# A change to a kernel

A Trainium2 kernel in Tile. Each change is traced through the code before it is run; then its result is given, and at the end why.

## The inputs

From the reference program:

~~~python
D_MODEL = 1024
BATCH = 1
SEQ = 512
DEPTH = 1
HEAD_DIM = 64
MEM_LEN = 256
GRID_W = 64
NA_HEADS = D_MODEL // (2 * HEAD_DIM)
NA_WIN_ROWS = 8
NA_WIN_COLS = 16
DIL_PAIRS = ((128, 1), (512, 4), (2048, 16))
DIL_GROUPS = len(DIL_PAIRS)
DIL_HEADS_PER_GROUP = D_MODEL // (4 * HEAD_DIM)
DIL_HEADS = DIL_GROUPS * DIL_HEADS_PER_GROUP
DIL_BLOCK = 128
MEM_HEADS = 4
T5_BUCKETS = 32
T5_MAX_DIST = 1024
N_GROUPS = 4
EXPERTS_PER_GROUP = 8
N_EXPERTS = N_GROUPS * EXPERTS_PER_GROUP
TOP_K = 2
D_EXPERT = D_MODEL // 2
MOE_BLOCK = 256
EPS = 1e-6
NEG_INF = -1e30
NA_W = NA_HEADS * HEAD_DIM
DIL_W = DIL_HEADS * HEAD_DIM
DIL_OUT_W = DIL_HEADS_PER_GROUP * HEAD_DIM
MEM_W = MEM_HEADS * HEAD_DIM
IN_COLS = 3 * NA_W + 3 * DIL_W + MEM_W
MIX_W = NA_W + DIL_OUT_W + MEM_W
IN_SPLITS = (NA_W, 2 * NA_W, 3 * NA_W, 3 * NA_W + DIL_W, 3 * NA_W + 2 * DIL_W, 3 * NA_W + 3 * DIL_W)
kernel_name = 'hybrid_natten_dilated_memory_hmoe_encoder'
_drawn_inputs = setup_inputs
def setup_inputs(seed: int = 0) -> dict:
    key = jax.random.key(seed)
    ks = jax.random.split(key, 18)
    f32 = jnp.float32
    def nrm(k, shape, sc):
        return jax.random.normal(k, shape, f32) * sc
    L = DEPTH
    return {
        'x': nrm(ks[0], (BATCH, SEQ, D_MODEL), 1.0),
        'mem': nrm(ks[1], (BATCH, MEM_LEN, D_MODEL), 1.0),
        'g_mix': 1.0 + nrm(ks[2], (L, D_MODEL), 0.02),
        'w_in': nrm(ks[3], (L, D_MODEL, IN_COLS), D_MODEL ** -0.5),
        'qk_gain': 1.0 + nrm(ks[4], (L, 3, 2, HEAD_DIM), 0.02),
        'na_rpb': nrm(ks[5], (L, NA_HEADS, 2 * NA_WIN_ROWS - 1, 2 * NA_WIN_COLS - 1), 0.1),
        't5_table': nrm(ks[6], (T5_BUCKETS, DIL_HEADS), 0.1),
        'g_mem': 1.0 + nrm(ks[7], (L, D_MODEL), 0.02),
        'w_mem_kv': nrm(ks[8], (L, D_MODEL, 2 * MEM_W), D_MODEL ** -0.5),
        'w_out': nrm(ks[9], (L, MIX_W, D_MODEL), MIX_W ** -0.5),
        'g_ffn': 1.0 + nrm(ks[10], (L, D_MODEL), 0.02),
        'w_r1': nrm(ks[11], (L, D_MODEL, N_GROUPS), D_MODEL ** -0.5),
        'b_r1': nrm(ks[12], (L, N_GROUPS), 0.01),
        'w_r2': nrm(ks[13], (L, D_MODEL, N_EXPERTS), D_MODEL ** -0.5),
        'b_r2': nrm(ks[14], (L, N_EXPERTS), 0.01),
        'w1': nrm(ks[15], (L, N_EXPERTS, D_MODEL, D_EXPERT), D_MODEL ** -0.5),
        'w3': nrm(ks[16], (L, N_EXPERTS, D_MODEL, D_EXPERT), D_MODEL ** -0.5),
        'w2': nrm(ks[17], (L, N_EXPERTS, D_EXPERT, D_MODEL), D_EXPERT ** -0.5),
    }
def setup_inputs(seed=0):
    import zlib
    import numpy as np
    out = dict(_drawn_inputs(seed))
    spreads = {}
    factors = {'g_mix': 3.76,
     'qk_gain': 4.464,
     'na_rpb': 2.933,
     't5_table': 3.163,
     'g_mem': 8.0,
     'b_r1': 23.648,
     'b_r2': 31.448,
     'g_ffn': 8.0}
    for name, (base, spread) in spreads.items():
        noise = np.random.default_rng([zlib.crc32(name.encode()), seed]).standard_normal(out[name].shape)
        drawn = base * np.exp(spread * noise) if base else spread * noise
        out[name] = jnp.asarray(drawn.astype(out[name].dtype))
    for name, factor in factors.items():
        out[name] = (out[name] * factor).astype(out[name].dtype)
    return out
~~~

## The kernel

This version passes the check below. Parts that the changes do not touch are left out, as marked.

~~~python
import math
from contextlib import ExitStack
import numpy as np
import concourse.bass as bass
import concourse.tile as tile
from concourse import mybir
from concourse.act_sets import SETS
from concourse.masks import make_identity
from concourse._compat import with_exitstack
F32 = mybir.dt.float32
F32R = mybir.dt.float32r
BF16 = mybir.dt.bfloat16
# ... lines 13 to 19 left out
P = 128
S = 512
D = 1024
KT = D // P
# ... lines 24 to 37 left out
def tile_encoder(ctx: ExitStack, tc, x, mem, g_mix, g_mem, g_ffk, w_in, w_kv, w_out, gains,
                 na_tab, dil_tab, w_r, b_r, w1, w3, w2, out):
    nc = tc.nc
    V = nc.vector
# ... lines 42 to 52 left out
    gx = cst.tile([P, KT], F32, name="gx")
    gm = cst.tile([P, KT], F32, name="gm")
    gfk = cst.tile([P, 2, KT], F32, name="gfk")
# ... lines 56 to 72 left out
    r2 = att_stack.enter_context(tc.tile_pool(name="r2", bufs=1, side="right"))
    wr = r2.tile([P, KT, 36], F32, name="wr")
    br = r2.tile([P, 36], F32, name="br")
    ps_stack = ExitStack()
    ps = ps_stack.enter_context(tc.tile_pool(name="ps", bufs=1, space=PS))
    def bank(tag, bufs, name):
        return ps.tile([P, 512], F32, name=name, tag=tag, bufs=bufs)
# ... lines 80 to 106 left out
    def phase():
        for g in sorted(active, key=lambda g: urgency.get(g, 5)):
# ... lines 109 to 124 left out
    def rstd_ops(st):
        return [
            ("V", 0.07, lambda: V.tensor_scalar(st[:, 1], st[:, 0], 1.0 / D, EPS, op0=ALU.mult, op1=ALU.add)),
            ("A", 0.1, lambda: nc.scalar.activation(st[:, 2], st[:, 1], AF.Ln)),
            ("A", 0.1, lambda: nc.scalar.activation(st[:, 2], st[:, 2], AF.Exp, scale=-0.5)),
            ("V", 0.07, lambda: V.tensor_mul(st[:, 3], st[:, 2], st[:, 2])),
            ("V", 0.07, lambda: V.tensor_mul(st[:, 3], st[:, 3], st[:, 1])),
            ("V", 0.07, lambda: V.tensor_scalar(st[:, 3], st[:, 3], -0.5, 1.5, op0=ALU.mult, op1=ALU.add)),
            ("V", 0.07, lambda: V.tensor_mul(st[:, 3], st[:, 3], st[:, 2])),
# ... lines 134 to 142 left out
    slots = [2 * NW - (8 * NG + 16) % (2 * NW)]
# ... lines 144 to 150 left out
    def halves(src, dst, eng=None):
        nc.scalar.activation(dst[0], src, AF.Copy)
# ... lines 153 to 155 left out
    class Group:
# ... lines 157 to 163 left out
        def load(self, parts=1):
            self.raw = granule("g", "wc").rearrange("p a (b c) -> p (a b) c", c=2 * P)
            src = self.src[:, self.col:self.col + 2 * P].rearrange("(k p) c -> p k c", p=P)
            for i in range(0, KT, KT // parts):
                ks = slice(i, i + KT // parts)
# ... lines 169 to 179 left out
        def products(self, a):
            if not self.dims:
                p = bank("pj", 2, "pj")
                for n, tok in enumerate(self.tokens(a)):
                    for k in range(KT):
                        amid.pop((a, k), lambda: None)()
                        th, tl = self.rows["h"][k][:, tok], self.rows["l"][k][:, tok]
                        o = p[0:th.shape[1], n * 2 * P:(n + 1) * 2 * P]
                        nc.tensor.matmul(o, th, self.hi[k], start=(k == 0), stop=False)
                        nc.tensor.matmul(o, th, self.lo[k], start=False, stop=False)
                        nc.tensor.matmul(o, tl, self.hi[k], start=False, stop=(k == KT - 1))
# ... lines 191 to 194 left out
            for k in range(4 * half, 4 * half + 4):
                h, l = self.hi[k][:, b * P:(b + 1) * P], self.lo[k][:, b * P:(b + 1) * P]
                th, tl = self.rows["h"][k], self.rows["l"][k]
                nc.tensor.matmul(self.p, h, th, start=(k == 0), stop=False)
                nc.tensor.matmul(self.p, h, tl, start=False, stop=False)
                nc.tensor.matmul(self.p, l, th, start=False, stop=(k == KT - 1))
# ... lines 201 to 219 left out
    def qk_post(g, a, p, gi, order, rot, fac, dst):
# ... lines 221 to 223 left out
        sq = r2.tile([P, 2 * P], F32, name="sq", tag="sq", bufs=1)
        raw = r2.tile([P, 4, 64], F32, name="raw", tag="raw", bufs=4)
        w = r2.tile([P, 3, 4], F32, name="rw", tag="rw", bufs=5)
        nc.scalar.activation(sq, p[:, 0:2 * P], AF.Square)
        nc.scalar.activation(raw.rearrange("p h d -> p (h d)"), p[:, 0:2 * P], AF.Copy)
# ... lines 229 to 231 left out
        V.tensor_scalar(w[:, 0], w[:, 0], rr(a), EPS, op0=ALU.mult, op1=ALU.add)
# ... lines 233 to 235 left out
        nc.scalar.activation(w[:, 1], w[:, 1], AF.Exp, scale=-0.5)
# ... lines 237 to 240 left out
        V.tensor_scalar(w[:, 2], w[:, 2], -0.5, 1.5, op0=ALU.mult, op1=ALU.add)
        V.scalar_tensor_tensor(w[:, 2], w[:, 2], r(a), w[:, 1], op0=ALU.mult, op1=ALU.mult)
        V.tensor_tensor(raw, raw, w[:, 2].unsqueeze(2).to_broadcast([P, 4, 64]), op=ALU.mult)
# ... lines 244 to 249 left out
        for hp in range(2):
            for d, s in places(dst[:, hp], q[:, hp * P:(hp + 1) * P], a, order, rot):
                nc.scalar.activation(d, s, AF.Copy, scale=gn[:, gi:gi + 1])
        g.left -= 1
    def v_post(g, a, p, fac, dst):
        yield
        yield 1
        nc.scalar.activation(dst, p[:, 0:2 * P], AF.Copy, scale=fac(a))
        g.left -= 1
    def v_edge(g, p):
        yield
        yield 1
        nc.scalar.activation(box_v["d"][0:64, 0, 0:256], p[0:64, 0:256], AF.Copy, scale=fac[0:64, 0, 0, 0:1])
        nc.scalar.activation(box_v["e"][0:64], p[0:64, 256:512].rearrange("p (h d) -> p h d", h=2), AF.Copy,
                             scale=fac[0:64, 2, 0, 0:1])
        g.left -= 1
    def v_turn(g, b, p, order, fac, dst):
# ... lines 267 to 269 left out
        if order == "cls":
            nc.scalar.activation(vt.rearrange("p (j s) -> p s j", j=4), by_tok(p), AF.Copy)
        else:
            d, s = by_col(vt), by_row(p)
            nc.scalar.activation(d[:, :, 8:64], s[:, :, 0:56], AF.Copy)
            nc.scalar.activation(d[:, :, 0:8], s[:, :, 56:64], AF.Copy)
# ... lines 276 to 283 left out
        V.tensor_tensor(dst, q.rearrange("p (i c) -> p i c", c=P),
                        fac.unsqueeze(2).to_broadcast([P, 4, P]), op=ALU.mult)
# ... lines 286 to 293 left out
    def softmax(lg, bias, lo, hi, pr, st, fill=True):
# ... lines 295 to 315 left out
    def evict_p(q, cs):
        m = len(cs)
        sv = r2.tile([P, 4, P], F32, name="pTs", tag="pT", bufs=2)[:, 0:2 * m].rearrange("p (j c) q -> p j c q", c=m)
# ... lines 319 to 332 left out
    live = [0]
# ... lines 334 to 337 left out
    def ptile(name):
        live[0] += 1
        return r2.tile([P, 2, 256], F32, name=name, tag="pr", bufs=NPR)
    NPR = 4
# ... lines 342 to 347 left out
    def mix_store(k, src, a=None):
# ... lines 349 to 356 left out
        nc.scalar.activation(h, src, AF.Copy)
        V.tensor_sub(l, src, h)
    def unit(g, place, a, qT, kT, ks, bias, lo, hi, v, vready, after, last, then=None):
# ... lines 360 to 362 left out
        pr = ptile("pr")
        st = r2.tile([P, 2, 4], F32, name="st", tag="st", bufs=6)
# ... lines 365 to 428 left out
    def dil_merge(hp, box):
        stt = dil[hp, "st"]
        yield
        cl = r2.tile([P, 4, 2, 2, 2], F32, name="cl", tag="nat", bufs=2)
        nat = r2.tile([P, 4, 2, 2, 2], F32, name="nat", tag="nat", bufs=2)
# ... lines 434 to 452 left out
        w = r2.tile([P, 6, 4, 2], F32, name="mrg", tag="mrg", bufs=2)
# ... lines 454 to 467 left out
        al = r2.tile([P, 4, 4], F32, name="al", tag="al", bufs=1)
# ... lines 469 to 484 left out
        acl = r2.tile([P, 4, 2, 2], F32, name="acl", tag="acl", bufs=2)
        V.tensor_copy(acl.rearrange("p j g h -> p (j g h)"), q[:, 0:16])
        box.append((w, acl))
    def dil_pv(hp, g, i, box, turn_of, vready):
# ... lines 489 to 525 left out
        if i == 3 and g == 1:
            tmp = r3.tile([P, 512], F32, name="dtmp", tag="dtmp", bufs=1)
            nc.scalar.activation(by_tok(tmp).rearrange("p s j -> p j s"), acc.rearrange("p (j s) -> p j s", j=4), AF.Copy)
# ... lines 529 to 542 left out
    mT = {c: [mT2[c][k // 2][:, k % 2, :] for k in range(KT)] for c in "hl"}
# ... lines 544 to 595 left out
    def room():
        return live[0] < NPR
# ... lines 598 to 607 left out
    for hp in range(2):
        dil[hp, "st"] = r2.tile([P, 4, 3, 2, 4], F32, name="dst", tag="dst", bufs=2)
# ... lines 610 to 623 left out
    def na_prefetch(n):
        if n < len(na_order) and n not in nab:
            hp, a = na_order[n]
            lo, hi = NA_KEYS[a]
            if not nab:
                box_v["b"] = rk.tile([P, 2, 2, 256], F32, name="nab", tag="G")
# ... lines 630 to 645 left out
    st = r2.tile([P, 4, 4], F32, name="rst", tag="rst", bufs=2)
    def rows_turn(a):
        q = [bank(f"lg{j}", 1, "rT") if a % 2 else pt("rT") for j in range(2)]
        for k in range(KT):
            nc.tensor.transpose(q[k // 4][:, k % 4 * P:(k % 4 + 1) * P], x_sb[:, a, k * P:(k + 1) * P], ident)
        return q
    def rows_split(a, q, *others):
        others = list(others) + [lambda: None] * 4
        ts = []
        for j in range(2):
            t = r2.tile([P, 2, 256], F32, name="rt", tag="pr", bufs=NPR).rearrange("p a (b c) -> p (a b) c", c=P)
            V.tensor_tensor(t, q[j].rearrange("p (b c) -> p b c", c=P), gx[:, 4 * j:4 * j + 4].unsqueeze(2).to_broadcast([P, 4, P]),
                            op=ALU.mult)
            ts.append(t)
        hl = [[hTg[p][j][:, :, a * P:(a + 1) * P] for p in "hl"] for j in range(2)]
        for j in range(2):
            nc.scalar.activation(hl[j][0], ts[j], AF.Copy)
# ... lines 663 to 666 left out
    def rows_squares(a):
        junk = r2.tile([P, D], BF16, name="junk", tag="pT", bufs=2)
        if a >= 2:
            V.tensor_tensor_reduce(junk, x_sb[:, a], x_sb[:, a], 1.0, 0.0, ALU.mult, ALU.add, st[:, 0, a:a + 1])
# ... lines 671 to 701 left out
    def factor(n):
        V.scalar_tensor_tensor(fac[:, n, 1], fac[:, n, 0], 1.0 / 64, fac[:, n, 0], op0=ALU.mult, op1=ALU.mult)
    mem_sb = granule("m", "mem_sb")
    ms = [[mem_sb[:, 2 * a + f] for f in range(2)] for a in range(2)]
    def mem_rows():
# ... lines 707 to 710 left out
        sm = r2.tile([P, 4, 4], F32, name="rst", tag="rst", bufs=2)
        for a in range(2):
            for f in range(2):
                junk = r2.tile([P, 512], BF16, name="junk", tag="pT", bufs=2)
                nc.scalar.activation(junk, ms[a][f], AF.Square, accum_out=sm[:, 0, 2 * f + a:2 * f + a + 1])
        for k in range(0, KT, 2):
# ... lines 717 to 724 left out
            for j in range(2):
                s = q[:, j * M:(j + 1) * M]
                nc.scalar.activation(mT["h"][k + j], s, AF.Copy, scale=gm[:, k + j:k + j + 1])
                V.scalar_tensor_tensor(mT["l"][k + j], s, gm[:, k + j:k + j + 1], mT["h"][k + j], op0=ALU.mult, op1=ALU.subtract)
            if k == 2:
                V.tensor_add(sm[:, 0, 0:2], sm[:, 0, 0:2], sm[:, 0, 2:4])
                V.tensor_copy(fac[:, 4, 0, 0:2], rstd_end(sm[:, :, 0:2]))
                V.scalar_tensor_tensor(fac[:, 4, 1, 0:2], fac[:, 4, 0, 0:2], 1.0 / 64, fac[:, 4, 0, 0:2], op0=ALU.mult, op1=ALU.mult)
    def consts_late():
# ... lines 734 to 741 left out
        V.tensor_tensor(wr, wr, gfk[:, 1].unsqueeze(2).to_broadcast([P, KT, 36]), op=ALU.mult)
# ... lines 743 to 786 left out
    def load_w(count=1):
        for _ in range(count):
# ... lines 789 to 800 left out
            if w == 1 and pr == NPAIR - 1 and q == 1:
                for k in (0, 2) if h else ():
                    for i in range(2):
                        nc.sync.dma_start(wt[pr, w, q, i][:, k:k + 2], w3[pr + 16 * i].rearrange("(p k) c -> p k c", k=KT)[:, 4 + k:6 + k, :])
            elif w < 2:
                nc.sync.dma_start(t, (w1, w3)[w][e].rearrange("(p k) c -> p k c", k=KT)[:, 4 * q:4 * q + 4, :])
# ... lines 807 to 855 left out
    x1 = xtile("x1")
    for a in range(4):
        nc.scalar.dma_start(x1[:, a], x_rows(x, a))
# ... lines 859 to 868 left out
    lg = r2.tile([P, 4, 36], F32, name="lgt")
# ... lines 870 to 876 left out
    at = small("at", [P, 4, 16])
    nc.gpsimd.iota(iota, pattern=[[1, P]], base=1, channel_multiplier=0, allow_small_or_imprecise_dtypes=True)
    nc.gpsimd.iota(places_, pattern=[[FAR, 2], [1, CAP]], base=1, channel_multiplier=0, allow_small_or_imprecise_dtypes=True)
    nc.gpsimd.iota(eid, pattern=[[1, NE]], base=0, channel_multiplier=0, allow_small_or_imprecise_dtypes=True)
    nc.gpsimd.memset(half[:, 0:16], 0.0)
    nc.gpsimd.memset(half[:, 16:32], FAR / P)
    nc.gpsimd.iota(pos1, pattern=[[P, 4]], base=1, channel_multiplier=1, allow_small_or_imprecise_dtypes=True)
    nc.gpsimd.iota(down, pattern=[[-1, 4]], base=4, channel_multiplier=0, allow_small_or_imprecise_dtypes=True)
    nc.gpsimd.memset(ones, 1.0)
    nc.gpsimd.memset(onef, 1.0)
    V.tensor_scalar(upper, iota, pos1[:, 0:1], None, op0=ALU.is_ge)
    def G_tile():
        return rk.tile([P, 4, 2, P], F32R, name="G", tag="G")
    th, tl, Gs, first_x = [None] * 4, [None] * 4, [], []
    class Task:
        def __init__(self, eng, dur, fn, deps):
            self.block = block[0]
            self.eng, self.dur, self.fn, self.deps, self.users = eng, dur, fn, [d for d in deps if d], []
            for d in self.deps:
                d.users.append(self)
            self.start, self.way = None, None
    tasks, block = [], [0]
    def task(eng, dur, fn, *deps):
        tasks.append(Task(eng, dur, fn, deps))
        return tasks[-1]
    def run_tasks():
        LAT = {"P": 0.15, "V": 0.13, "A": 0.2, "G": 0.15}
        def way(t):
            if t.way is None:
                t.way = t.dur + max([way(u) + (LAT[t.eng] if u.eng == t.eng != "P" else 0.2 if u.eng != t.eng else 0) for u in t.users], default=0)
            return t.way
        free, end, order, left = dict.fromkeys(LAT, 0.0), {}, [], list(tasks)
        for t in tasks:
            way(t)
        while left:
            best = None
            for t in left:
                if all(d in end for d in t.deps):
                    at = max([free[t.eng]] + [end[d] + (0 if d.eng == t.eng == "P" else LAT[d.eng] if d.eng == t.eng else 0.2) for d in t.deps])
                    key = (at, -t.way - LEAD * (3 - t.block))
                    if best is None or key < best[0]:
                        best = (key, t, at)
            _, t, at = best
            t.start, end[t] = at, at + t.dur
            free[t.eng] = at + t.dur
            left.remove(t)
            order.append(t)
        for t in order:
            t.fn()
    wop_order = ((0, 1), (0, 0), (1, 1), (2, 1), (3, 1), (1, 0), (2, 0), (3, 0))
    NF = 3
    FIRST, LISTED = wop_order[:NF], wop_order[NF:]
    LEAD = 1.0
    def route():
        x_done, sq_done, lgt_done, free_lg, tb_done, pt_free, rl_done, mb_done, wop_prev, f_done = {}, {}, {}, {}, {}, [], {}, {}, [], {}
        parts, last_p, x_got = {}, [], {}
        def add_x(a, n, p):
            sl = x1[:, a, n * 512:(n + 1) * 512]
            V.tensor_add(sl, sl, p)
        def square(a, n):
            junk = r3.tile([P, 512], BF16, name="junk", tag="dtmp", bufs=1)
            nc.scalar.activation(junk, x1[:, a, n * 512:(n + 1) * 512], AF.Square, accum_out=sqs[:, a, n:n + 1])
        def rows(a):
            st = {}
            def turn_x(n):
                st["q", n] = bank("pt", NPT, "tTp")
                for k in range(4):
                    c = n * 512 + k * P
                    nc.tensor.transpose(st["q", n][:, k * P:(k + 1) * P], x1[:, a, c:c + P], ident)
            def copy(n):
                if "tT" not in st:
                    st["tT"] = r3.tile([P, 2, 512], F32, name="tT", tag=("qTm", "kvm")[a % 2])
                nc.scalar.activation(st["tT"][:, n], st["q", n], AF.Copy)
            def logits_x(n):
                if n == 1:
                    st["l"] = bank(f"lg{a % 2}", 1, "rl")
                for k in range(4):
                    nc.tensor.matmul(st["l"][:, 0:36], st["tT"][:, n, k * P:(k + 1) * P], wr[:, 4 * n + k, :],
                                     start=(n == 1 and k == 0), stop=(n == 0 and k == 3))
            rl = None
            for n in (1, 0):
# ... lines 958 to 964 stand in the diff
            w = [task("V", 0.07, lambda: V.tensor_add(s[:, 0], sqs[:, a, 0:1], sqs[:, a, 1:2]), sq_done.get((a, 0)), sq_done.get((a, 1)))]
            for eng, dur, f in rstd_ops(s):
                w.append(task(eng, dur, f, w[-1]))
            r_done = w[-1]
            lgt = task("V", 0.17, lambda: V.scalar_tensor_tensor(lg[:, a], st["l"][:, 0:36], r, br, op0=ALU.mult, op1=ALU.add), rl, r_done)
            def high():
                if a < 3:
                    th[a], tl[a] = [qk_tile("th", F32R).rearrange("p a b -> p (a b)") for _ in range(2)]
                else:
                    t = big.tile([P, 4, 512], F32R, name="th3", tag="va")
# ... lines 975 to 991 stand in the diff
            def temp(*shape):
                n = used[0]
                used[0] += math.prod(shape)
                s = slice(n, used[0])
                return lambda: st["scr"][:, s].rearrange("p (k e) -> p k e", k=shape[0]) if len(shape) == 2 else st["scr"][:, s]
            d4, bias, ge, mm, d, fm, ps_, ix = temp(4), temp(4), temp(4), temp(16), temp(NE), temp(NE), temp(2), temp(2)
            C, Cg, best, where = temp(2, 16), temp(2, 16), temp(8), temp(8)
            G4, FL, o, g = lg[:, a, 0:4], lg[:, a, 4:36], O[:, :, a], gt[:, :, a]
            def m(i):
                return mm()[:, i:i + 1]
            def v(dur, fn, *deps):
                return task("V", dur, fn, *deps)
            def first():
                st["scr"] = r2.tile([P, 4, 64], F32, name="scr", tag="raw", bufs=4).rearrange("p h d -> p (h d)")
                V.tensor_reduce(m(0), G4, axis=AX.X, op=ALU.max)
            t0 = v(0.07, first, lgt)
            t = v(0.15, lambda: V.scalar_tensor_tensor(d4(), G4, m(0), down, op0=ALU.is_equal, op1=ALU.mult), t0)
            t = v(0.1, lambda: V.tensor_reduce(m(1), d4(), axis=AX.X, op=ALU.max), t)
            t = v(0.07, lambda: V.tensor_scalar(bias(), d4(), m(1), NEG, op0=ALU.not_equal, op1=ALU.mult), t)
            t = v(0.11, lambda: V.tensor_tensor(fm().rearrange("p (g e) -> p g e", g=4), FL.rearrange("p (g e) -> p g e", g=4),
                                                bias().unsqueeze(2).to_broadcast([P, 4, 8]), op=ALU.add), t)
            best_ = v(0.1, lambda: V.max(best(), fm()), t)
            t = v(0.15, lambda: V.max_index(where().bitcast(U32), best(), fm()), best_)
            t = v(0.07, lambda: V.tensor_copy(ix(), where()[:, 0:2].bitcast(U32)), t)
            o0, o1 = [v(0.14, lambda k=k: V.tensor_scalar(o[:, k], eid, ix()[:, k:k + 1], None, op0=ALU.is_equal), t) for k in range(2)]
            def rank_mm():
                st["q"] = bank(f"lg{a % 2}", 1, "rk")[:, 0:NE]
                nc.tensor.matmul(st["q"], ones, half, start=True, stop=False)
                for b in range(a):
                    nc.tensor.matmul(st["q"], ones, mb[:, b], start=False, stop=False)
                for k in range(2):
                    nc.tensor.matmul(st["q"], upper, o[:, k], start=False, stop=(k == 1))
            rk_ = task("P", 0.15, rank_mm, lgt, o0, o1, *[mb_done[b] for b in range(a)])
            mb_done[a] = v(0.1, lambda: V.tensor_add(mb[:, a], o[:, 0], o[:, 1]), o0, o1)
            t = v(0.14, lambda: V.tensor_mul(d(), mb[:, a], st["q"]), mb_done[a], rk_)
            t = v(0.1, lambda: V.tensor_add(at[:, a], d()[:, 0:16], d()[:, 16:32]), t)
            for j in range(2):
                def slots(j=j):
                    if not Gs:
                        Gs.append(G_tile())
                    V.tensor_scalar(Gs[0][:, a, j], places_, at[:, a, j:j + 1], None, op0=ALU.is_equal)
                G_last.append(v(0.2, slots, t))
            ge_ = v(0.07, lambda: V.tensor_scalar(ge(), G4, m(0), None, op0=ALU.subtract), t0)
            ge_ = task("A", 0.2, lambda: nc.scalar.activation(ge(), ge(), AF.Exp, accum_out=m(8)), ge_)
            e_ = v(0.07, lambda: V.tensor_sub(m(6), best()[:, 1:2], best()[:, 0:1]), best_)
            e_ = task("A", 0.1, lambda: nc.scalar.activation(m(6), m(6), AF.Exp), e_)
            g0 = v(0.1, lambda: V.tensor_scalar(g[:, 0:1], m(6), 1.0, m(8), op0=ALU.add, op1=ALU.mult), e_, ge_)
            g0 = v(0.07, lambda: V.reciprocal(g[:, 0:1], g[:, 0:1]), g0)
            g1 = v(0.07, lambda: V.tensor_mul(g[:, 1:2], g[:, 0:1], m(6)), g0)
            E, eng, slow = (V, "V", 1) if a in ON_DVE else (nc.gpsimd, "G", 2)
            def e(dur, fn, *deps):
                return task(eng, dur * slow, fn, *deps)
            c_ = e(0.1, lambda: E.tensor_add(C(), o[:, :, 0:16], o[:, :, 16:32]), o0, o1)
            def v0():
                t = (r3, r2)[a // 2].tile([P, S], F32R, name="val", tag=("vt", "pT")[a // 2], bufs=2)
                st["A"], st["v"] = t[:, 0:256].rearrange("p (k s) -> p k s", k=2), t[:, 256:352].rearrange("p (k v e) -> p k v e", k=2, v=3)
                E.tensor_scalar(st["v"][:, :, 0], C(), pos1[:, a:a + 1], None, op0=ALU.mult)
            v_ = e(0.17, v0, c_)
            vg = e(0.1, lambda: E.tensor_mul(Cg(), C(), g.unsqueeze(2).to_broadcast([P, 2, 16])), c_, g1)
            v1 = e(0.08, lambda: E.tensor_copy(st["v"][:, :, 1], Cg()), vg, v_)
            v2 = e(0.1, lambda: E.tensor_sub(st["v"][:, :, 2], Cg(), st["v"][:, :, 1]), v1)
# ... lines 1053 to 1059 stand in the diff
                    first_x.append(bank("pj", 2, "xq"))
                for k in (2 * i, 2 * i + 1):
                    for n, t in enumerate((th[a], tl[a])):
                        nc.tensor.matmul(first_x[i][:, (k % 2) * 256:(k % 2) * 256 + 256], t[:, k * P:(k + 1) * P], Gs[0][:, a],
# ... lines 1064 to 1070 stand in the diff
                    tb[0] = bank("pv", 1, "tb")
                for k in range(2):
                    nc.tensor.matmul(tb[0][:, 0:48], st["A"][:, k], st["v"][:, k].rearrange("p v e -> p (v e)"),
                                     start=(a == 0 and k == 0), stop=(a == 3 and k == 1))
            tb_done[a] = task("P", 0.1, table, A_[1], A_[0], v2, tb_done.get(a - 1))
        for a, n in LISTED:
            block[0] = a
            def mm(a=a, n=n):
                wo_products(a, n, (0, 1, 2, 3))
                parts[a, n] = pos[n]
            p = task("P", 2.57, mm, *wop_prev[-2:-1], *last_p)
            last_p[:] = [p]
            x_done[a, n] = task("V", 0.6, lambda a=a, n=n: add_x(a, n, parts[a, n]), p)
            wop_prev.append(x_done[a, n])
            sq_done[a, n] = task("A", 0.62, lambda a=a, n=n: square(a, n), x_done[a, n])
        G_last = []
        for a in range(4):
            block[0] = a
            rows(a)
        task("P", 3.0, lambda: None, x_got[3, 1])
        run_tasks()
    ON_DVE = (3,)
    tab = small("tab", [P, 32])
    slot = small("slot", [P, 4, 16])
    gate = small("gate", [P, 16])
    tb = [None]
    def wo_post(a, n, p, last):
        yield 6
        sl = x1[:, a, n * 512:(n + 1) * 512]
        V.tensor_add(sl, sl, p)
        if last:
            junk = r3.tile([P, 512], BF16, name="junk", tag="dtmp", bufs=1)
            nc.scalar.activation(junk, sl, AF.Square, accum_out=sqs[:, a, n:n + 1])
    pos = {}
    def wo_products(a, n, ks):
        p = pos[n] = bank("pj", 2, "wop")
        for k in ks:
            h, l = wo_parts[n, k]
            mh, ml = [t[:, k] for t in mixb[a]] if k < 4 else (mixh[k][:, a * P:(a + 1) * P], mixl[k][:, a * P:(a + 1) * P])
            nc.tensor.matmul(p, mh, h, start=(k == ks[0]), stop=False)
            nc.tensor.matmul(p, mh, l, start=False, stop=False)
            nc.tensor.matmul(p, ml, h, start=False, stop=(k == ks[-1]))
    def ready(ks):
        return lambda: all(mixh[k] for k in ks)
    for n in range(2):
        for a in range(4):
            def products():
                wo_products(a, n, (4, 5, 6, 7))
                join(wo_post(a, n, pos[n], False))
            def before():
                for w, k in (((1, 4 + a),), ((0, a), (1, a)))[n]:
                    wo_split(w, k)
                if a == 3 and n == 0:
                    load_wo(1, 0)
                if a == 0 and n == 1:
                    load_w()
                if a == 3 and n == 1:
                    load_w(4)
            until(ready((4, 5, 6, 7)))
            step(products, before)
    for a, n in FIRST:
        def products():
            wo_products(a, n, (0, 1, 2, 3))
            join(wo_post(a, n, pos[n], True))
        until(lambda: a in done_last)
        step(products)
    until(lambda: not active)
    assert not soft_q and not out_q
    route()
    load_w(2)
    keep.close()
    moe = ExitStack()
    ring_ = moe.enter_context(tc.tile_pool(name="ringd", bufs=1, reuse_waits="tile"))
    for kind in "dejk":
        rings[kind] = ring_
        ring_.tile([P, 4, 512], F32, name="place", tag="ring" + kind)
    load_w(4)
    att_stack.close()
    wk_ = moe.enter_context(tc.tile_pool(name="wk", bufs=1, side="right", reuse_waits="tile"))
    rings["v"] = rings["w"] = wk_
    for tag, n, bufs in (("xT", 2, 6), ("u", 2, 1), ("uT", 2, 1), ("ringw", 8, 1), ("ringv", 8, 1)):
        for _ in range(bufs):
            wk_.tile([P, n * 256], F32, name="place", tag=tag, bufs=bufs)
    def scale_x(q, k0):
        xT = wk_.tile([P, 2, 2 * P], F32, name="xT", tag="xT", bufs=6)
        V.tensor_tensor(xT, q, gfk[:, 0, k0:k0 + 2].unsqueeze(2).to_broadcast([P, 2, 2 * P]), op=ALU.mult)
        return xT
    xT = [scale_x(q.rearrange("p (k s) -> p k s", k=2), 2 * i) for i, q in enumerate(first_x)]
    for a in range(4):
        V.tensor_scalar(slot[:, a], tb[0][:, 0:16], float(a * P), None, op0=ALU.subtract)
# ... lines 1161 to 1170 left out
    def spread(pr):
        G = G_tile()
        V.tensor_tensor(G, places_.unsqueeze(1).unsqueeze(1).to_broadcast([P, 4, 2, P]),
                        at[:, :, pr:pr + 2].unsqueeze(3).to_broadcast([P, 4, 2, P]), op=ALU.is_equal)
        return G
    def gather(G, k0):
        q = trp("xTp")
        for k in (k0, k0 + 1):
            for n, (t, a) in enumerate((t, a) for a in range(4) for t in (th, tl)):
                nc.tensor.matmul(q[:, 2 * (k - k0):2 * (k - k0) + 2, :], t[a][:, k * P:(k + 1) * P], G[:, a],
# ... lines 1181 to 1184 left out
    def up_half(pr, w, q, p, between=()):
        for k in range(4 * q, 4 * q + 4):
            for h in range(2):
                o = pr % 2 * P + h * 64
                nc.tensor.matmul(p[h * 64:(h + 1) * 64, :], xT[k // 2][:, k % 2, o:o + 64], wt[pr, w, q, h][:, k % 4, :],
                                 start=(k == 0), stop=(k == KT - 1), skip_group_check=True)
# ... lines 1191 to 1194 left out
    def up(pr, w, between=()):
# ... lines 1196 to 1199 left out
    def combine(pr, c0, n, ot, yh, yl):
        def chunks():
            for a in range(4):
# ... lines 1203 to 1205 left out
                sl = x1[:, a, c0:c0 + n]
# ... lines 1207 to 1224 left out
    G = Gs[0]
# ... lines 1226 to 1228 left out
    def gate_half(pr):
        nonlocal G, between
        if pr:
            p1 = up(pr, 0, between)
        else:
# ... lines 1234 to 1237 left out
            xT.extend([gather(G, k0) for k0 in (4, 6)])
# ... lines 1239 to 1242 left out
        if pr % 2 == 0 and pr + 2 < NPAIR:
            G = spread(pr + 2)
        return u
    def hidden(pr, u):
# ... lines 1247 to 1255 left out
        if rest:
            nxt.append(gather(G, pr % 2 * 4))
# ... lines 1258 to 1261 left out
        nc.scalar.activation(uT, t, AF.Copy)
        if rest:
            nxt.append(gather(G, pr % 2 * 4 + 2))
# ... lines 1265 to 1267 left out
    def expert_out(pr, uT):
        ot = one_hot(pr)
        ys = [ps2.tile([P, 512], F32, name="y", tag="hy", bufs=2) for _ in range(2)]
        for q in range(2):
            for n, y in enumerate(ys):
# ... lines 1273 to 1277 left out
                if q:
                    yh, yl = [wk_.tile([P, 512], F32R, name="y" + c, tag="y" + c, bufs=2) for c in "hl"]
                    nc.scalar.activation(yh, y, AF.Copy, scale=gate[:, pr:pr + 1])
                    V.scalar_tensor_tensor(yl, y, gate[:, pr:pr + 1], yh, op0=ALU.mult, op1=ALU.subtract)
                    between.append(combine(pr, n * 512, 512, ot, yh, yl))
            load_w(2)
    def last_out(pr, uT):
# ... lines 1285 to 1294 left out
        def gated(c0, n):
            yh, yl = [wk_.tile([P, 512], F32R, name="y" + c, tag="xT", bufs=6)[:, 0:n] for c in "hl"]
            nc.scalar.activation(yh, yt[c0], AF.Copy, scale=gate[:, pr:pr + 1])
            V.scalar_tensor_tensor(yl, yt[c0], gate[:, pr:pr + 1], yh, op0=ALU.mult, op1=ALU.subtract)
# ... lines 1299 to 1302 left out
        def store(c, c0, a):
            sl = x1[:, a, c0:c0 + 512]
# ... lines 1305 to 1328 left out
    for pr in range(NPAIR - 1):
# ... lines 1330 to 1341 left out
    with tc.If(flag > 0):
        with tc.tile_pool(name="ov", bufs=1) as ov, tc.tile_pool(name="ovps", bufs=1, space=PS) as ovs:
            with tc.For_i(0, NE) as e:
                ws = []
                for w, (src, kk) in enumerate(((w1, KT), (w3, KT), (w2, 4))):
                    t = ov.tile([P, kk, KT * 512 // kk], F32, name=f"ow{w}")
# ... lines 1348 to 1350 left out
                for a in range(4):
# ... lines 1352 to 1354 left out
                    V.tensor_add(t, th[a], tl[a])
                    o = ov.tile([P, D], F32, name="ovo")
                    nc.sync.dma_start(o, x_rows(out, a))
                    tT = ov.tile([P, KT, P], F32, name="ovtT")
                    for k in range(KT):
# ... lines 1360 to 1363 left out
                    for w in range(2):
                        p = ovs.tile([P, F], F32, name=f"ovh{w}")
                        for k in range(KT):
                            nc.tensor.matmul(p, tT[:, k], ws[w][:, k], start=(k == 0), stop=(k == KT - 1))
# ... lines 1368 to 1376 left out
                    for n in range(2):
# ... lines 1378 to 1380 left out
                        V.scalar_tensor_tensor(o[:, n * 512:(n + 1) * 512], y, gv, o[:, n * 512:(n + 1) * 512],
                                               op0=ALU.mult, op1=ALU.add)
                    nc.sync.dma_start(x_rows(out, a), o)
def _tables(na_rpb, t5_table):
# ... lines 1385 to 1387 left out
    rp = np.concatenate([na_rpb.reshape(8, 15 * 31), np.full((8, 1), neg, np.float32)], axis=1)
# ... lines 1389 to 1403 left out
    tp = np.concatenate([t5_table, np.full((1, 12), neg, np.float32)], axis=0)
# ... lines 1405 to 1412 left out
def _layout(inp):
# ... lines 1414 to 1416 left out
    d = {
        "x": a["x"][0], "mem": a["mem"][0],
        "g_mix": a["g_mix"][0].reshape(KT, P).T, "g_mem": a["g_mem"][0].reshape(KT, P).T, "g_ffk": np.stack([a["g_ffn"][0].reshape(P, KT), a["g_ffn"][0].reshape(KT, P).T], axis=1),
# ... lines 1420 to 1441 left out
~~~

## The check

Each version is built for the chip and then run in the instruction-level simulator with its race detector on. The run must end, and the outputs must be finite and agree with the reference within bounds. A version can fail by a data race, a semaphore race, a deadlock, NaN or inf, wrong values, a read of memory that it has not written, or a refusal by the build. The simulator fills memory that was never written with NaN and refuses most reads of bytes that still belong to an earlier tile. Tile gives a tile its slot at its first write; tiles of one tag take their slots in the order in which the code first writes them, while other ready work may be reordered; a deadlock over slots is found when the kernel is built.

## Change 1, to the kernel above

~~~diff
--- before.py
+++ after.py
@@ -958,7 +958,7 @@
                 t = task("P", 0.44, lambda n=n: turn_x(n), x_done.get((a, n)), *pt_free[-NPT:][:1] if len(pt_free) >= NPT else ())
                 c = task("A", 0.48, lambda n=n: copy(n), t, rl_done.get(a - 2))
                 pt_free.append(c)
-                rl = task("P", 0.8, lambda n=n: logits_x(n), c, rl, free_lg.get(a - 2))
+                rl = task("P", 0.8, lambda n=n: logits_x(n), c, rl, *free_lg.get(a - 2, ()))
             rl_done[a] = rl
             s = rst[:, :, a:a + 1]
             r = s[:, 3]
@@ -975,17 +975,14 @@
                     th[a], tl[a] = t[:, 0:2].rearrange("p a b -> p (a b)"), t[:, 2:4].rearrange("p a b -> p (a b)")
                 nc.scalar.activation(th[a].rearrange("p (k q) -> p q k", k=KT), x1[:, a].rearrange("p (q k) -> p q k", k=KT),
                                      AF.Copy, scale=r)
-            def full(n):
-                st["f", n] = r2.tile([P, 2, 256], F32, name="xr", tag="pr", bufs=NPR).rearrange("p a b -> p (a b)")
-                nc.scalar.activation(st["f", n].rearrange("p (k q) -> p q k", k=4),
-                                     x1[:, a].rearrange("p (q k) -> p q k", k=KT)[:, :, 4 * n:4 * n + 4], AF.Copy, scale=r)
             def low(n):
                 c = slice(n * 512, (n + 1) * 512)
-                nc.gpsimd.tensor_sub(tl[a][:, c], st["f", n], th[a][:, c])
-            hi_done = task("A", 1.05, high, r_done)
+                V.scalar_tensor_tensor(tl[a][:, c].rearrange("p (k q) -> p k q", k=4),
+                                       x1[:, a].rearrange("p (q k) -> p k q", k=KT)[:, 4 * n:4 * n + 4], r,
+                                       th[a][:, c].rearrange("p (k q) -> p k q", k=4), op0=ALU.mult, op1=ALU.subtract)
+            hi_done = task("A", 2.05, high, r_done)
             for n in range(2):
-                f_done[a, n] = task("A", 0.62, lambda n=n: full(n), r_done, f_done.get((a - 2, n)))
-                f_done[a, n] = task("G", 1.23, lambda n=n: low(n), hi_done, f_done[a, n])
+                f_done[a, n] = task("V", 0.72, lambda n=n: low(n), hi_done)
             choose(a, lgt)
         def choose(a, lgt):
             st, used = {}, [0]
@@ -1053,7 +1050,7 @@
             rc = task("A", 0.2, lambda: nc.scalar.activation(rank[:, a], st["q"], AF.Copy), rk_)
             t = [v(0.11, lambda k=k: V.tensor_tensor_reduce((d, fm)[k](), o[:, k], st["q"], 1.0, 0.0, ALU.mult, ALU.add, ps_()[:, k:k + 1]), rk_, t)
                  for k in range(2)]
-            free_lg[a] = t[1]
+            free_lg[a] = (t[1], rc)
             A_ = [e(0.24, lambda k=k: E.tensor_scalar(st["A"][:, k], places_, ps_()[:, k:k + 1], None, op0=ALU.is_equal), t[k], v_) for k in range(2)]
             def first_gather(i):
                 if a == 0:
@@ -1064,7 +1061,7 @@
                                          start=(a == 0 and k % 2 == 0 and n == 0), stop=(a == 3 and n == 1), skip_group_check=True)
             gt_ = None
             for i in range(2):
-                gt_ = task("P", 0.43, lambda i=i: first_gather(i), *G_last[-2:], f_done[a, 0], x_got.get((a - 1, i)), last_p[0], gt_)
+                gt_ = task("P", 0.43, lambda i=i: first_gather(i), *G_last[-2:], f_done[a, 0], x_got.get((a - 1, i)), last_p[0], gt_, x_done[LISTED[i - 2]])
                 x_got[a, i] = gt_
             def table():
                 if a == 0:
~~~

### Trace

1. The diff, hunk by hunk.
 - Hunk 1: `logits_x` now unpacks `*free_lg.get(a - 2, ())` as dependencies. It concerns the PSUM tags `lg0`/`lg1`.
 - Hunk 2: `full(n)` goes, and with it the tile `xr` on tag `pr` of pool `r2`. `low(n)` moves from `nc.gpsimd.tensor_sub` to one `V.scalar_tensor_tensor` reading `x1`, `r` and `th[a]` and writing `tl[a]`. `hi_done` has duration 2.05, and `f_done[a, n]` is now a "V" task depending on `hi_done` only.
 - Hunk 3: `free_lg[a]` becomes the tuple `(t[1], rc)`.
 - Hunk 4: `first_gather` gains the dependency `x_done[LISTED[i - 2]]`, which concerns tag `pj`.

2. Hunks 1 and 3: does every reader of `free_lg` accept a tuple? The printed reader is the `logits_x` line. For a = 0 and 1, `a - 2` is negative, so the default `()` unpacks to nothing. For a = 2 it unpacks `(t[1], rc)` of row 0, and for a = 3 that of row 1. Both members are Task objects, because `v(...)` returns `task(...)` and `rc` is assigned from `task("A", ...)` just above. Each row's `choose` runs at the end of `rows(a)`, so row 0's entry exists before row 2 asks. The added member `rc` is the ScalarE read of `st["q"]`, which sits in bank `lg{a % 2}`. That bank is the one row a + 2 takes next under name `rl`, so the new edge places that matmul after the read in the written order. This closes.

3. Could the new edges make a cycle in `run_tasks`? `Task` takes only already created tasks as `deps`, and `d.users.append(self)` points forward, so the graph is acyclic by construction. The `while left` loop therefore always finds a task with all deps in `end`.

4. Hunk 4: is `x_done[LISTED[i - 2]]` a legal key? `LISTED = wop_order[3:]` = (2,1), (3,1), (1,0), (2,0), (3,0). For i = 0 the index is -2, giving (2,0). For i = 1 it is -1, giving (3,0). The loop `for a, n in LISTED` fills `x_done` for all five before `rows(a)` is called. `first_x.append(bank("pj", 2, "xq"))` takes the two `pj` slots, last used by the `wop` tiles of those same two entries. Waiting for their `add_x` reads keeps the first write of each `xq` behind the last read of the slot's old tile. This closes.

5. Hunk 2, removal of `full`: does anything still read `st["f", n]`? Within the hunk the only reader was the old `low`, which is replaced. No other printed line names that key. The `pr` tag loses these allocations, which only reduces pressure on its slots. The old `f_done.get((a - 2, n))` protected reuse of the `xr` tiles and goes with them.

6. Hunk 2, engine and memory of the new operation. Output `tl[a]` is an F32R tile on SBUF, `x1` is an SBUF tile loaded by DMA and updated by `add_x`, `th[a]` is SBUF, and `r = s[:, 3]` with `s = rst[:, :, a:a + 1]` has shape [P, 1], a per-partition scalar. VectorE may read all of these. All start at partition 0 as printed, so the two SBUF tensor inputs share a quadrant, and the Trainium skill's hang condition in its VectorE page, inputs that start in different quadrants, does not arise.

7. Order of the values: `high` writes `th[a]` before `low` reads it, through `hi_done`. `first_gather` reads columns `k * P:(k + 1) * P` for k = 0 to 3, which are columns 0 to 511, the range of n = 0, and it depends on `f_done[a, 0]`. That closes. The n = 1 half is read by the later `gather(G, 4)` and `gather(G, 6)`, issued after `route()`.

8. Now the shapes, the remaining question: do the three tensor operands of `low` agree?
 - `c = slice(n * 512, (n + 1) * 512)`. `tl[a][:, c]` is [128, 512], and `.rearrange("p (k q) -> p k q", k=4)` makes it [128, 4, 128].
 - `th[a][:, c].rearrange("p (k q) -> p k q", k=4)` is also [128, 4, 128].
 - `x1[:, a]` has 1024 columns, as `x1[:, a, n * 512:(n + 1) * 512]` for n = 0, 1 shows. Taken in the order p, q, k, the rearranged view with KT = 8 would be [128, 128, 8]. In that order the index `[:, 4 * n:4 * n + 4]` would apply to q, as the second dimension. The result would then be [128, 4, 8].
 For n = 0 that would select q = 0 to 3 with all eight k: columns 0 to 31 of the row. For n = 1 it would select columns 32 to 63. So with q second `in0` would hold 32 elements per partition, while the output and `in1` hold 512.

9. Could the view be meant to have the k dimension second? The removed line wrote `[:, :, 4 * n:4 * n + 4]` on a "p q k" view, which gave [128, 128, 4] against a destination rearranged to "p q k". The new line drops the middle colon, while the other operands use "p k q". Only a "p k q" rearrangement would make `[:, 4 * n:4 * n + 4]` equal [128, 4, 128]. With q second the last dimension would be 8 against 128, and no dimension would be 1, so it would not be a broadcast; elsewhere the kernel spells broadcasts with `to_broadcast`.

10. When is this line met? `run_tasks` calls `t.fn()` for every task while the kernel is traced. `low(0)` of some row runs there on every schedule, so an instruction mismatched in this way would be constructed during the build, before any simulated instruction. An elementwise operation with 512 output elements and 32 elements from one input cannot be consistent. The Trainium skill's page on scalar operands and write accounting says the writes must match the destination pattern exactly or the chip hangs, so even an unrefused form would not give a correct run. The builder's own shape test is not printed, but a mismatch of operand shapes is the kind of fault that such a check catches.

11. Weighing: steps 2 to 7 closed, and the dependency additions make the order tighter. The certain fault, with q as the second dimension, would be the view of `x1` in `low`, shape [128, 4, 8] against [128, 4, 128], met first and on every schedule. If the view had q second and the builder let it through, wrong values in `tl` would be the next outcome, since `x1` columns 0 to 31 are not those that `th` was made from. The forecast is a refusal while the kernel is being built.

Verdict before the run: the build refuses it (chance of passing: 3 in 100).

### Result

The version deadlocked.

~~~text
DeadlockException: Deadlock detected!
Tile rl_4887 (needed by I-4888, InstMatmult from kernel.py::954) is waiting for a slot of tag 'lg1' of pool 'ps' (bufs=1); all of that tag's slots are held by rk_4856.
If the tiles on a line above must be live at the same time, raise bufs= for their tag or give some of them another tag.
  line 1435, in kernel: with _tile.TileContext(nc) as tc:
~~~

## Trying a fix

The message says that `rl_4887`, written by the matmul of `logits_x`, waits for the one slot of `lg1`, held by `rk_4856`. With `lg{a % 2}` these are rows 3 and 1. `rk` has four readers: the `tensor_mul`, `rc` and the two `tensor_tensor_reduce` tasks. The `tensor_mul` precedes both reduces, but `free_lg[a] = (t[1], rc)` leaves out `t[0]`. As `t[1]` leads to row 3's `rl`, its `way` is larger and `run_tasks` puts it first. The `low` tasks that hunk 2 moved to VectorE then likely push `t[0]` behind that `rl`, so the slot is wanted while a later-written read still holds it. A repair can make `rl` follow every last reader. The tuple is the place, since both halves of `logits_x` unpack it.

~~~diff
--- before.py
+++ after.py
@@ -1051,5 +1051,5 @@
             t = [v(0.11, lambda k=k: V.tensor_tensor_reduce((d, fm)[k](), o[:, k], st["q"], 1.0, 0.0, ALU.mult, ALU.add, ps_()[:, k:k + 1]), rk_, t)
                  for k in range(2)]
-            free_lg[a] = (t[1], rc)
+            free_lg[a] = (*t, rc)
             A_ = [e(0.24, lambda k=k: E.tensor_scalar(st["A"][:, k], places_, ps_()[:, k:k + 1], None, op0=ALU.is_equal), t[k], v_) for k in range(2)]
             def first_gather(i):
~~~

Both reduces and `rc` now precede the next `rl` of the tag in the written order, and the `tensor_mul` precedes the reduces, so `rk` has no reader left behind `rl`. Tile counts and space stay unchanged, and an added dependency on an earlier task cannot form a cycle. The remaining risk is that the changed task order exposes another slot wait, or a wrong value that the deadlock hid, which weighs moderately. Chance of passing: 80 in 100.

The patched version passed the check.

The run confirms that giving `rl` an edge from both reductions ends the slot deadlock and that the whole version passes; it was not run on a chip. It does not show which task stood between `t[0]` and `rl`. The patch cures the fault and keeps all of the change. It gives up only the freedom to write the next `rl` ahead of `t[0]`. The printed code shows no other place that needs mending.

## Why change 1 failed

The rule comes from the check's text: tiles of one tag are first written in the order of the code, and a deadlock over slots is found at build. With one slot, the next tile's first write waits for every reader of the old tile. A reader that the code writes out later is safe only if it can still be scheduled ahead of that write; writing every reader out first makes that certain.

Inside the comprehension, `rk_, t` still means the earlier `t`, so the two reductions are siblings. The original `free_lg[a] = t[1]` had the same gap; only its task order, likely through `low` on "G", protected it.

On a chip. The build stops while the instructions are being ordered, so no program exists and nothing reaches a chip.

The trace in hindsight. Step 2 went wrong. It checked that `(t[1], rc)` holds tasks and that `rc` precedes `rl`, then closed without listing every reader of `st["q"]`. That `t[1]` covers `t[0]` was assumed; their identical dependencies `rk_, t` show otherwise. Step 3 tested only the task graph for cycles, which says nothing of slots.

Steps 8 to 10 built the forecast on the `x1` operand of `low`. The builder's refusal was assumed, as step 10 itself noted. The deadlock is reported at `with _tile.TileContext(nc) as tc:`, and scheduling is done on leaving that context, so every `low` had been traced without refusal. The patched version leaves that line untouched and meets the value bounds, so neither the refusal nor the wrong values of step 11 occurred. Step 11's "certain fault" was therefore false too. The printed code shows why that operand gave values within the bounds: the added line has `"p (q k) -> p k q"`, so the slice takes four of the eight k with all 128 q, [128, 4, 128] and 512 elements, and step 8 took the view in the wrong order. Step 11's "tighter" order is true but was not enough.

To carry over. Where a hand-made task order governs a tag with few slots, list every reader of the tile whose slot is taken next. Check that each is an ancestor of the new tile's first write or is otherwise sure to come before it, especially when a change moves work between engines. Two tasks made in one comprehension are not ordered by their list position.
